# A change to a kernel

A Trainium2 kernel in raw Bass. Each change is traced through the code before it is run; then its result is given, and at the end why.

## The inputs

From the reference program:

~~~python
D_MODEL = 1024
BATCH = 1
SEQ = 128
DEPTH = 2
DEC_BATCH = 1
DEC_SEQ = 256
PAST_LEN = 128
GRID_W = 64
N_MIXERS = 2
N_HGRN_LAYERS = (DEPTH + 1) // 2
N_ATTN_LAYERS = DEPTH // 2
HGRN_HEADS = D_MODEL // 128
HGRN_DK = D_MODEL // HGRN_HEADS
HGRN_DV = D_MODEL // HGRN_HEADS
HGRN_CHUNK = 32
DIFF_HEADS = 8
DIFF_QK_DIM = D_MODEL // (2 * DIFF_HEADS)
DIFF_V_DIM = D_MODEL // DIFF_HEADS
ROPE_THETA = 10000.0
Q_BLOCK = 128
MOE_GROUPS = 4
MOE_EXPERTS_PER_GROUP = 4
MOE_N_EXPERTS = MOE_GROUPS * MOE_EXPERTS_PER_GROUP
MOE_TOP_K = 2
MOE_D_FF = D_MODEL // 2
EPS = 1e-6
kernel_name = "hybrid_hgrn2_diffattn_hmoe_diffusion_step"
~~~

The reference program's inputs, by name, type and shape:

~~~text
x_prompt: float32 [1, 128, 1024]
x_sample: float32 [1, 256, 1024]
c: float32 [1, 1024]
cache_k: float32 [1, 1, 128, 8, 2, 64]
cache_v: float32 [1, 1, 128, 8, 128]
state_hgrn: float32 [1, 1, 2, 8, 128, 128]
c_ctx: float32 [1024]
norm_g: float32 [2, 2, 1024]
w_ada: float32 [2, 1024, 6144]
b_ada: float32 [2, 6144]
hgrn_w_in: float32 [1, 1024, 5120]
hgrn_lb_logits: float32 [1, 2, 1024]
hgrn_onorm_g: float32 [1, 128]
hgrn_w_out: float32 [1, 1024, 1024]
attn_w_qkv: float32 [1, 1024, 3072]
attn_qn_g: float32 [1, 64]
attn_kn_g: float32 [1, 64]
attn_lambda: float32 [1, 4, 64]
attn_subln_g: float32 [1, 128]
attn_w_out: float32 [1, 1024, 1024]
moe_w_group: float32 [2, 1024, 4]
moe_b_group: float32 [2, 4]
moe_w_expert: float32 [2, 1024, 16]
moe_b_expert: float32 [2, 16]
moe_w_gate: float32 [2, 16, 1024, 512]
moe_w_up: float32 [2, 16, 1024, 512]
moe_w_down: float32 [2, 16, 512, 1024]
~~~

## The kernel

This version passes the check below. Parts that the changes do not touch are left out, as marked.

~~~python
from contextlib import ExitStack
import numpy as np
import concourse.bass as bass
from concourse import mybir
ALU = mybir.AluOpType
ACT = mybir.ActivationFunctionType
F32 = mybir.dt.float32
I32 = mybir.dt.int32
U8 = mybir.dt.uint8
X_AXIS = mybir.AxisListType.X
P = 128
D = 1024
KC = D // P
T = 3
TOK = T * P
HEADS = 8
LEVELS = 7
PAIRED = 5
EXPERTS = 16
GROUPS = 4
SLOTS = 64
PAIRS = EXPERTS // 2
DFF = 512
EPS = 1e-6
DQK = 64
GRID_W = 64
# ... lines 27 to 39 stand in the diff
N_CONST = const_layout()
def shape_constants():
    c = np.zeros((P, N_CONST), np.float32)
    def put(name, a):
        lo, hi = CONST[name]
        c[:, lo:hi] = np.asarray(a, np.float32).reshape(P, hi - lo)
# ... lines 46 to 48 left out
    put("iota", np.tile(i % SLOTS, (P, 1)))
# ... lines 50 to 52 left out
    half = DQK // 2
    inv = (np.float32(10000.0) ** (-np.arange(0, half, 2, dtype=np.float32) / np.float32(half))).astype(np.float32)
    rope = np.zeros((P, 2, 2, 2, 2, half // 2), np.float64)
    for t in range(2):
        pos = t * P + i
        for rc, coord in enumerate((pos // GRID_W, pos % GRID_W)):
            ang = (coord.astype(np.float32)[:, None] * inv).astype(np.float32).astype(np.float64)
            rope[:, t, 0, rc, 0] = rope[:, t, 0, rc, 1] = np.cos(ang)
            rope[:, t, 1, rc, 0] = -np.sin(ang)
            rope[:, t, 1, rc, 1] = np.sin(ang)
# ... lines 63 to 68 stand in the diff
        half_block = 1 << n
        same = s // (2 * half_block) == t // (2 * half_block)
        masks[:, n] = same & (s // half_block % 2 == 0) & (t // half_block % 2 == 1)
# ... lines 72 to 76 left out
class Chain:
    def __init__(self, eng, sem):
        self.eng, self.sem, self.n, self.turn = eng, sem, 0, 0
    def __call__(self, ins):
        self.n += 1
        ins.then_inc(self.sem, 1)
        self.eng.wait_ge(self.sem, self.turn + self.n)
def trunk(nc, a, out):
    with ExitStack() as ctx:
# ... lines 86 to 89 left out
        ring = [sb(f"ring{s}", [P, 4096]) for s in range(RING)]
        x = sb("x", [P, T, D])
        xn = sb("xn", [P, T, D])
        uT = sb("uT", [P, KC, TOK])
        gates = sb("gates", [P, 2, D])
# ... lines 95 to 113 left out
        bank = [ctx.enter_context(nc.psum_tensor(f"bank{b}", [P, 512], F32)) for b in range(8)]
        def const(name):
            return con[:, CONST[name][0]:CONST[name][1]]
        ident, tri, iota, ones = const("ident"), const("tri"), const("iota"), const("ones")
        selcol = const("selcol")
        rope = const("rope").rearrange("p (t s n) -> p t s n", t=2, s=2)
        def cols(slot):
# ... lines 121 to 128 stand in the diff
        phase = sem("phase")
        x_in, mask_in, small_in, c_in, late_in = sem("x_in"), sem("mask_in"), sem("small_in"), sem("c_in"), sem("late_in")
        c_ready, c_sigmoid, zeroed = sem("c_ready"), sem("c_sigmoid"), sem("zeroed")
        small_T = sem("small_T")
        signals = dict(
# ... lines 134 to 138 left out
            uT_act=("uT_act", 0, 12), oT_act=("uT_act", 4, 12), uT2_act=("uT_act", 8, 12),
            uT_dve=("uT_dve", 0, 12), oT_dve=("uT_dve", 4, 12), uT2_dve=("uT_dve", 8, 12),
# ... lines 141 to 154 stand in the diff
        def need(eng, n, name, count):
            _, before, each = signals[name]
            eng.wait_ge(S[n][name], count + before + n * each)
# ... lines 158 to 170 left out
            def t(name, shape, dt=F32):
                return sb("hg_" + name, shape, dt, stack)
# ... lines 173 to 178 left out
        def attn_memory(stack):
            def t(name, shape, dt=F32):
                return sb("at_" + name, shape, dt, stack)
            return dict(raw=t("raw", [P, 2, 512]), qT=t("qT", [P, HEADS, T, P]), kT=t("kT", [P, HEADS, 4, P]),
                        v=t("v", [P, T + 1, D]))
# ... lines 184 to 201 stand in the diff
        AT["ck"] = xn[:, 2, :]
        at_tmp = uT[:, :, :].rearrange("p k t -> p (k t)")
        AT["rt"] = AT["raw"][:, 0, :]
# ... lines 205 to 210 stand in the diff
        def passes(eng, n):
            eng.wait_ge(S[n]["passes_ready"], 1)
            return eng.value_load(MOE["npass"][0:1, 0:1], min_val=1, max_val=6)
        def expert_passes(eng, n, before, body, after=None):
            def whole(p, base):
                before(p)
                body(0, base, True, False)
                with eng.Fori(1, PAIRS - 1) as i:
# ... lines 219 to 225 stand in the diff
                with eng.Fori(1, count) as p:
                    whole(p, p * PAIRS)
            return count
        block = ctx.enter_context(nc.Block())
        @block.sync
        def _(sp):
            def ada(n, slot, blk, turn):
                if not isinstance(turn, int) or turn > 0:
                    sp.wait_ge(used[n][slot], turn)
                src = a["w_ada"][n].rearrange("(p k) (b n) -> p k b n", k=KC, b=12)
                sp.dma_start(cols(slot), src[:, :, blk, :]).then_inc(full[n][slot], 16)
            def block512(n, slot, w, blk, turn):
                sp.wait_ge(used[n][slot], turn)
                src = w.rearrange("(k p) (b n) -> p k b n", p=P, n=512)
                sp.dma_start(cols(slot), src[:, :, blk, :]).then_inc(full[n][slot], 16)
            def head(h, slot, turn):
                if not isinstance(turn, int) or turn > 0:
                    sp.wait_ge(used[0][slot], turn)
                src = a["hgrn_w_in"][0].rearrange("(k p) (f h n) -> p k f h n", p=P, f=5, h=HEADS)
                for f in range(4):
                    sp.dma_start(head_cols(slot)[:, :, f, :], src[:, :, f, h, :]).then_inc(full[0][slot], 16)
            def experts(n):
                def body(i, it, first, last):
# ... lines 249 to 256 stand in the diff
            sp.dma_start(x_rows[:, 0, :], a["x_prompt"][0]).then_inc(x_in, 16)
            sp.dma_start(x_rows[:, 1:3, :], a["x_sample"][0].rearrange("(t p) d -> p t d", p=P)).then_inc(x_in, 16)
            for blk in range(4):
                ada(0, blk, blk, 0)
            sp.dma_start(masks[:, :, :].rearrange("p n t -> p (n t)"), a["const_mask"]).then_inc(mask_in, 16)
            sp.dma_start(HG["s0"][:, :, :], a["state_hgrn"][0, 0].rearrange("n h p v -> p (n h) v")).then_inc(hg["states_in"], 16)
# ... lines 263 to 275 left out
            count = experts(0)
            for b in range(4):
                sp.wait_ge(used[0][b], count * PAIRS + uses_before[0][b])
                ada(1, b, b, 0)
            for b in range(2):
                sp.wait_ge(used[0][4 + b], count * PAIRS + uses_before[0][4 + b])
                src = a["attn_w_qkv"][0].rearrange("(k p) (b n) -> p k b n", p=P, n=512)
                sp.dma_start(cols(4 + b), src[:, :, b, :]).then_inc(full[1][4 + b], 16)
            for b in range(4):
                block512(1, b, a["attn_w_qkv"][0], 2 + b, 1)
            for b, (slot, turn) in enumerate(((4, 1), (5, 1), (0, 2), (1, 2), (2, 2), (3, 2), (4, 2), (5, 2))):
# ... lines 287 to 294 stand in the diff
        @block.tensor
        def _(pe):
            mm = nc.tensor.matmul
            def ada_block(n, slot, turn, to):
                pe.wait_ge(full[n][slot], 16 * (turn + 1))
# ... lines 300 to 304 left out
            def turn_mod(n, blk, raw, b, to, count):
# ... lines 306 to 308 left out
                last.then_inc(S[n]["mod_T"], 1)
# ... lines 310 to 321 left out
            def gate(n, raw, which):
                for q in range(4):
                    need(pe, n, "diag", 4 * which + q + 1)
                    mm(bank[q][:, :], ones, raw[:, q % 2, :], start=True, stop=True).then_inc(S[n]["gate_mm"], 1)
            def to_features(n, src, ready, count, name, banks=(0, 1, 2, 3)):
# ... lines 327 to 330 left out
                else:
                    pe.wait_ge(ready, count)
                for k in range(KC):
# ... lines 334 to 338 left out
                    last.then_inc(S[n][done], 1)
            def w_out(n):
                need(pe, n, "oT_act", 4)
                need(pe, n, "oT_dve", 4)
                for half in range(2):
                    pe.wait_ge(full[n][4 + half], full_before[n][4])
                    for t in range(T):
# ... lines 346 to 351 left out
                        last.then_inc(S[n]["out_mm"], 1)
                    nc.tensor.drain().then_inc(used[n][4 + half], 1)
            def experts(n):
# ... lines 355 to 361 left out
                last.then_inc(s["logit_mm"], 1)
# ... lines 363 to 373 left out
                    last = nc.tensor.transpose(bank[5][:, 20 * t:20 * t + 20], m["lT"][:, t * P:(t + 1) * P],
                                               ident[0:20, 0:20])
# ... lines 376 to 382 left out
                need(pe, n, "h_act", 3)
                need(pe, n, "h_dve", 3)
                pe.wait_ge(s["passes_ready"], 1)
                def full_slot(slot, it):
                    pe.wait_ge(full[n][slot], it * 16 + (full_before[n][slot] + 16))
# ... lines 388 to 394 stand in the diff
                                      m["h"][:, t, (4 * half + k) * P:(4 * half + k + 1) * P],
                                      m["g"][:, t, :, :], start=(t == 0), stop=(t == T - 1))
                    last.then_inc(s["gathered"], 1)
                def gate_up(e, part, it):
                    slot = 2 * e + part
                    full_slot(slot, it)
                    for k in range(KC):
                        for g in range(2):
                            last = mm(bank[2 + e][64 * g:64 * g + 64, 256 * part:256 * part + 256],
                                      m["xe"][:, k, 64 * e:64 * e + 64],
# ... lines 405 to 433 stand in the diff
                        if half == 0:
                            last.then_inc(s["oe_mm"], 1)
# ... lines 436 to 460 stand in the diff
                    pe.wait_ge(s["hT_ready"], it + 1)
                    down(it)
                def before(p):
# ... lines 464 to 473 stand in the diff
            pe.wait_ge(c_ready, 1)
            raw = HG["raw"]
            modulation(0, raw, [(b, b, 0) for b in range(4)])
            to_features(0, xn, "xn_ready", T, "x")
            def proj(h, b, turn, part):
                w = head_cols(4 + b)
                if part == 0:
                    pe.wait_ge(full[0][4 + b], turn * 64 + 64)
                if part < 6:
                    f = (0, 2, 3)[part // 2]
                    to = bank[part // 2]
                    if part % 2 == 0:
                        pe.wait_ge((hg["q_ready"], hg["zf_ready"], hg["zb_ready"])[part // 2], h)
# ... lines 487 to 505 left out
            def blocks3(to, lhs, rhs, size):
                for t in range(T):
                    for g in range(P // size):
                        here = slice(t * P + g * size, t * P + (g + 1) * size)
# ... lines 510 to 519 left out
            def scan(h, b, turn, following, before):
# ... lines 521 to 565 left out
                for t, (sf, sbk) in ((1, (HG["s0"][:, h, :], HG["s1"][:, 1, :])),
                                     (2, (HG["s1"][:, 0, :], HG["s0"][:, h + HEADS, :]))):
                    to, here = bank[7][:, t * P:(t + 1) * P], slice(t * P, (t + 1) * P)
# ... lines 569 to 616 left out
            def turn_heads(m):
# ... lines 618 to 620 left out
                src = AT["kp"][:, (m // 3) % 2, :] if m >= 6 and m % 3 == 0 else AT["sq"][:, m % 2, :]
# ... lines 622 to 702 left out
        def _(act):
            A = nc.scalar.activation
            def squares(n, name):
                for t in range(T):
                    A(xn[:, t, :], x[:, t, :], ACT.Square, accum_out=stat[:, 0, t:t + 1]).then_inc(S[n][name], 1)
            def root(n, ready, name, count=T, row=1):
                need(act, n, ready, 1)
                A(stat[:, 2, 0:count], stat[:, row, 0:count], ACT.Sqrt).then_inc(S[n][name], 1)
            def modulate(n, done, name, banks=(0, 1, 2, 3)):
                for k in range(0, KC, 2):
# ... lines 713 to 716 left out
                    last.then_inc(S[n][name], 1)
            def raw_out(n, raw, b, to, slot, uses, turned):
# ... lines 719 to 721 left out
                A(raw[:, b, :], bank[to][:, :], ACT.Copy).then_inc(S[n]["mod_raw"], 1)
            def gate_out(n, base, banks=(0, 1, 2, 3)):
                for c in range(2):
                    for half in range(2):
                        q = 2 * c + half
                        need(act, n, "gate_mm", base + q + 1)
                        A(gates[:, c, 512 * half:512 * half + 512], bank[banks[q]][:, :], ACT.Copy)\
                            .then_inc(S[n]["gate_ready"], 1)
            def turned_out(n):
                for k in range(0, KC, 2):
                    need(act, n, "oT_done", k + 1)
                    A(uT[:, k, :], bank[k % 4][:, 0:TOK], ACT.Identity, scale=head_gain[:, n:n + 1])\
                        .then_inc(S[n]["oT_act"], 1)
            def experts(n):
                s, m = S[n], MOE
                squares(n, "squares2")
                root(n, "mean2", "root2")
# ... lines 739 to 745 stand in the diff
                A(m["t4"][:, 6, :, :], m["t4"][:, 5, :, :], ACT.Exp).then_inc(s["expert_exp"], 1)
# ... lines 747 to 757 stand in the diff
                        rows(it + 1)
                    act.wait_ge(s["hT_done"], it + 1)
# ... lines 760 to 770 stand in the diff
            act.dma_start(small_rows[0:32, :], a["norm_g"].rearrange("l n (k p) -> (l n k) p", p=P)).then_inc(small_in, 16)
            act.dma_start(bias_rows[:, :], a["b_ada"].rearrange("l (k p) -> (l k) p", p=P)).then_inc(small_in, 16)
# ... lines 773 to 783 left out
            A(c_sig[:, :, :], c_raw[:, :, :], ACT.Sigmoid).then_inc(c_sigmoid, 1)
# ... lines 785 to 791 left out
            def head_out(h, b, heads_done):
# ... lines 793 to 795 left out
                A(HG["q"][:, b, :], bank[0][:, 0:TOK], ACT.Copy).then_inc(hg["q_ready"], 1)
                act.wait_ge(hg["qzz"], h * 3 + 2)
                A(HG["ff"][:, b, :], bank[1][:, 0:TOK], ACT.Sigmoid)
                A(HG["kf"][:, b, :], bank[1][:, 0:TOK], ACT.Sigmoid, scale=-1.0).then_inc(hg["zf_ready"], 1)
                act.wait_ge(hg["qzz"], h * 3 + 3)
                A(HG["fb"][:, b, :], bank[2][:, 0:TOK], ACT.Sigmoid)
                A(HG["kb"][:, b, :], bank[2][:, 0:TOK], ACT.Sigmoid, scale=-1.0).then_inc(hg["zb_ready"], 1)
            def rest_out(h, b, turn):
                act.wait_ge(hg["kbT"], h + 1)
                A(HG["kbT"][:, :, :], bank[6][:, :], ACT.Copy).then_inc(hg["kbT_ready"], 1)
# ... lines 806 to 840 left out
            for b in range(18):
# ... lines 842 to 851 left out
                if 1 <= b <= 12:
                    m = b - 1
                    part, rest = divmod(m, 6)
                    half, t = divmod(rest, T)
                    act.wait_ge(at["turned"], m + 1)
                    dst = AT["qT"] if part == 0 else AT["kT"]
# ... lines 858 to 910 left out
        def _(dve):
# ... lines 912 to 923 left out
            def block_columns(n, blk, to, count):
                need(dve, n, "mod_T", count)
                here = (bass.ds(blk, 1) if not isinstance(blk, int) else slice(blk, blk + 1))
# ... lines 927 to 936 left out
            def gate_diagonals(n, raw, part, which):
                need(dve, n, "mod_cols", 12)
                need(dve, n, "mod_T", 12)
                for q in range(4):
# ... lines 941 to 943 left out
                    v.tensor_tensor(raw[:, q % 2, :].rearrange("p (j m) -> p j m", j=4),
                                    ident.unsqueeze(1).broadcast_to([P, 4, P]),
                                    parts[:, part, 4 * half:4 * half + 4, c].unsqueeze(2).broadcast_to([P, 4, P]),
                                    ALU.mult).then_inc(S[n]["diag"], 1)
            def modulate(n, done, name):
                for k in range(1, KC, 2):
# ... lines 950 to 953 left out
                    last.then_inc(S[n][name], 1)
            def turned_out(n):
                for k in range(1, KC, 2):
                    need(dve, n, "oT_done", k + 1)
                    v.tensor_scalar(uT[:, k, :], bank[k % 4][:, 0:TOK], head_gain[:, n:n + 1], None, ALU.mult)\
                        .then_inc(S[n]["oT_dve"], 1)
            def update_x(n, tmp):
                for m in range(6):
                    half, t = divmod(m, T)
                    c = 0 if t == 0 else 1
                    here = slice(512 * half, 512 * half + 512)
# ... lines 965 to 968 left out
                    v.tensor_tensor(x[:, t, here], x[:, t, here], tmp[:, m % 2, :], ALU.add).then_inc(S[n]["x_updated"], 1)
            def head_mean(n, sums):
                v.tensor_scalar(stat[:, 1, 0:24], sums, 1.0 / P, EPS, ALU.mult, ALU.add).then_inc(S[n]["o_mean"], 1)
# ... lines 972 to 976 left out
            def head_norm_end(n, done):
                need(dve, n, "o_root", 1)
                own(v.reciprocal(stat[:, 0, 0:24], stat[:, 2, 0:24]))
                for t in range(T):
                    o = xn[:, t, :].rearrange("p (h d) -> p h d", h=HEADS)
                    r = stat[:, 0, 8 * t:8 * t + 8].unsqueeze(2).broadcast_to([P, HEADS, P])
                    ins = v.tensor_tensor(o, o, r, ALU.mult)
                    if done is not None:
                        ins.then_inc(done, 1)
                    else:
                        own(ins)
            def experts(n):
# ... lines 989 to 1003 stand in the diff
                first = const("first").unsqueeze(1).broadcast_to([P, T, 4])
                def b4(a1):
                    return a1.unsqueeze(2).broadcast_to([P, T, 4])
                def first_of(values, top, to, tmp, tmp1):
                    own(v.tensor_tensor(t4[:, tmp, :, :], values, b4(top), ALU.is_equal))
# ... lines 1009 to 1013 left out
                v.tensor_tensor(t4[:, 0, :, :], gl, b4(t1[:, 0, :]), ALU.subtract).then_inc(s["group_centred"], 1)
# ... lines 1015 to 1019 left out
                own(v.tensor_reduce(t4[:, 4, :, :], t16[:, :, :, :], X_AXIS, ALU.add))
                es = t4[:, 4, :, :]
                own(v.tensor_reduce(t1[:, 2, :], es, X_AXIS, ALU.max))
                v.tensor_tensor(t4[:, 5, :, :], es, b4(t1[:, 2, :]), ALU.subtract).then_inc(s["expert_centred"], 1)
                first_of(es, t1[:, 2, :], 7, 3, 1)
# ... lines 1025 to 1044 stand in the diff
                own(v.scalar_tensor_tensor(m["r"][:, :, 0:16], m["sel"][:, :, :], -NOT_HERE, rank, ALU.mult, ALU.add))
                own(v.tensor_scalar(m["r"][:, :, 0:16], m["r"][:, :, 0:16], NOT_HERE, None, ALU.add))
                own(v.tensor_reduce(m["nf"][:, 0:1], bank[6][:, 48:64], X_AXIS, ALU.max))
                own(v.tensor_scalar(m["nf"][:, 1:6], const("over"), m["nf"][:, 0:1], None, ALU.is_lt))
                own(v.tensor_reduce(m["nf"][:, 6:7], m["nf"][:, 1:6], X_AXIS, ALU.add))
                own(v.tensor_scalar(m["nf"][:, 7:8], m["nf"][:, 6:7], 1.0, None, ALU.add))
                v.tensor_copy(m["npass"][:, :], m["nf"][:, 7:8]).then_inc(s["passes_ready"], 1)
                def onehots(pair):
                    for t in range(T):
                        rr = m["r"][:, t, bass.ds(pair * 2, 2)]
# ... lines 1055 to 1115 stand in the diff
                .then_inc(c_ready, 1)
            own(v.memset(HG["att"][:, :], 0.0))
            dve.wait_ge(small_T, 1)
# ... lines 1119 to 1132 left out
            def scan(h, b, turn, before):
                kf, ff, q = HG["kf"][:, b, :], HG["ff"][:, b, :], HG["q"][:, b, :]
                tf, qaf = HG["tf"], HG["qaf"]
                dve.wait_ge(used[0][4 + b], turn + 1)
                dve.wait_ge(hg["o_done"], h)
                v.tensor_copy(HG["v"][:, b, :, :], bank[3][:, 0:TOK].rearrange("p (t n) -> p t n", t=T)).then_inc(hg["v_ready"], 1)
# ... lines 1139 to 1142 left out
                def total(n):
                    pair = tot[n - 1].rearrange("p (b two) -> p b two", two=2)
                    v.tensor_tensor(tot[n], pair[:, :, 0], pair[:, :, 1], ALU.mult).then_inc(hg["totals"], 1)
# ... lines 1146 to 1149 left out
                for n in range(LEVELS):
# ... lines 1151 to 1158 left out
                    pair = tot[n].rearrange("p (b two) -> p b two", two=2)
# ... lines 1160 to 1200 left out
            for m in range(6):
                half, t = divmod(m, T)
                here = xn[:, t, 512 * half:512 * half + 512]
# ... lines 1204 to 1230 left out
            for b in range(12):
                part, rest = divmod(b, 6)
# ... lines 1233 to 1319 left out
        def _(pool):
            g = nc.gpsimd
            def scan(h, b):
# ... lines 1323 to 1325 left out
                g.tensor_tensor(HG["kd"][:, :], HG["kf"][:, b, :], kb, ALU.add).then_inc(hg["kd"], 1)
                g.tensor_tensor(HG["qab"][:, :], q, fb, ALU.mult).then_inc(hg["qa_b"], 1)
                tot, lo = fb, 0
                for n in range(LEVELS):
# ... lines 1330 to 1334 left out
                    pair = tot.rearrange("p (b two) -> p b two", two=2)
# ... lines 1336 to 1339 left out
                    g.tensor_tensor(qv[:, :, 0, :], qv[:, :, 0, :],
                                    pair[:, :, 1].unsqueeze(2).broadcast_to([P, blocks, half]), ALU.mult)
                    g.tensor_tensor(kv[:, :, 1, :], kv[:, :, 1, :],
                                    pair[:, :, 0].unsqueeze(2).broadcast_to([P, blocks, half]), ALU.mult)\
                        .then_inc(hg["qa_b"], 1)
                    tot, lo = new, lo + blocks
# ... lines 1346 to 1354 stand in the diff
        "moe_w_gate", "moe_w_up", "moe_w_down"]
_OUTS = [("y_prompt", (1, P, D)), ("y_sample", (1, 2 * P, D)), ("new_k", (1, 1, P, HEADS, 2, DQK)),
# ... lines 1357 to 1365 left out
    data.update(const_f=const_f, const_mask=const_mask)
# ... lines 1367 to 1376 left out
~~~

## The check

Each version is built for the chip and then run in the instruction-level simulator with its race detector on. The run must end, and the outputs must be finite and agree with the reference within bounds. A version can fail by a data race, a semaphore race, a deadlock, NaN or inf, wrong values, a read of memory that it has not written, or a refusal by the build. The simulator fills memory that was never written with NaN and refuses most reads of bytes that still belong to an earlier tile.

## Change 1, to the kernel above

~~~diff
--- before.py
+++ after.py
@@ -27,13 +27,14 @@
 LAYER_IDX = 1
 LAM_INIT = 0.8 - 0.6 * float(np.exp(-0.3 * LAYER_IDX))
 NOT_HERE = 1000.0
+PLACED = 8 + 2 * T
 RING = 6
 COND = [(0, 0, 1), (1, 1, 3)]
 CONST = {}
 def const_layout():
     at = 0
     for name, n in (("ident", P), ("tri", P), ("iota", P), ("ones", P), ("selcol", 2),
-                    ("rope", 2 * 2 * DQK), ("over", 5), ("first", 4), ("pad", 1)):
+                    ("rope", 2 * 2 * DQK), ("over", 5), ("first", 4), ("base", EXPERTS), ("pad", 1)):
         CONST[name] = (at, at + n)
         at += n
     return at
@@ -63,6 +64,7 @@
     put("rope", rope)
     put("over", np.tile(np.arange(1, 6) * SLOTS, (P, 1)))
     put("first", np.tile([4, 3, 2, 1], (P, 1)))
+    put("base", np.tile(np.arange(EXPERTS) * SLOTS, (P, 1)))
     masks = np.zeros((P, 2 * LEVELS + 1, P), np.uint8)
     s, t = i[:, None], i[None, :]
     for n in range(LEVELS):
@@ -121,8 +123,8 @@
             return ring[slot][:, :].rearrange("p (k n) -> p k n", k=KC)
         def head_cols(slot):
             return ring[slot][:, :].rearrange("p (k f n) -> p k f n", k=KC, f=4)
-        def down_cols(slot):
-            return ring[slot][:, :].rearrange("p (k n) -> p k n", k=4)
+        def down_rows(slot):
+            return ring[slot][:, :].rearrange("p (g j n) -> p g j n", g=2, j=2)
         full = [[sem(f"full{n}_{s}") for s in range(RING)] for n in range(2)]
         used = [[sem(f"used{n}_{s}") for s in range(RING)] for n in range(2)]
         own_dve = [sem(f"own_dve{n}") for n in range(2)]
@@ -141,14 +143,15 @@
             mod_raw=("mod_raw", 0, 12), mod_T=("mod_T", 0, 12),
             mod_cols=("mod_cols", 0, 12), mod_ready=("mod_ready", 0, 2), diag=("diag", 0, 8),
             gate_mm=("gate_mm", 0, 8), gate_ready=("gate_ready", 0, 8), out_mm=("out_mm", 0, 6),
-            x_updated=("x_updated", 0, 12), logit_mm=("logit_mm", 0, 1), logit_biased=("logit_biased", 0, 1),
+            x_updated=("x_updated", 0, 6), logit_mm=("logit_mm", 0, 1), logit_biased=("logit_biased", 0, 1),
             logit_T=("logit_T", 0, 1), group_centred=("group_centred", 0, 1), group_exp=("group_exp", 0, 1),
             expert_centred=("expert_centred", 0, 1), expert_exp=("expert_exp", 0, 1), selected=("selected", 0, 1),
             rank_mm=("rank_mm", 0, 1), h_T=("h_T", 0, 6), h_act=("h_act", 0, 3), h_dve=("h_dve", 0, 3))
         shared = {name: sem(name) for name in sorted({v[0] for v in signals.values()})}
         S = [{k: sem(f"{k}{n}") for k in (
-            "passes_ready", "onehot", "oe_mm", "shifted", "weighted", "gathered", "xe_act", "xe_dve", "silu",
-            "h_ready", "wt_done", "wc_ready", "hT_done", "hT_ready", "oe_ready", "y_ready", "acc_done",
+            "passes_ready", "onehot", "oe_mm", "shifted", "gathered", "xe_act", "xe_dve", "silu",
+            "h_ready", "hT_done", "hT_ready", "oe_ready", "oe_out", "all_out", "rows0", "rows1", "rows2",
+            "scaled", "placed", "added",
         )} for n in range(2)]
         for n in range(2):
             S[n].update({name: shared[v[0]] for name, v in signals.items()})
@@ -184,18 +187,23 @@
         def moe_memory(stack):
             def t(name, shape, dt=F32):
                 return sb("moe_" + name, shape, dt, stack)
-            return dict(h=t("h", [P, T, D]), acc=t("acc", [P, T, D]), lT=t("lT", [20, TOK]), lg=t("lg", [P, T, 20]),
-                        r=t("r", [P, T, EXPERTS + 2]), w=t("w", [P, T, EXPERTS + 2]), sel=t("sel", [P, T, EXPERTS]),
+            return dict(h=t("h", [P, T, D]), own=t("own", [P, T, D]), lT=t("lT", [20, TOK]), lg=t("lg", [P, T, 20]),
+                        r=t("r", [P, T, EXPERTS + 2]), sel=t("sel", [P, T, EXPERTS]),
+                        sel2=t("sel2", [P, 2, T, EXPERTS]), place=t("place", [P, 2, T, EXPERTS]),
+                        rank=t("rank", [P, 2, T]), first_row=t("first_row", [P, 2, T]), pw=t("pw", [P, 2, T]),
+                        here=t("here", [P, 2, T]), below=t("below", [P, 2, T]), rowf=t("rowf", [P, 2, T]),
+                        row=t("row", [P, 2, T], I32), hw=t("hw", [P, 2, T]), flag=t("flag", [P, 1]),
                         t4=t("t4", [P, 12, T, 4]), t16=t("t16", [P, T, 4, 4]), t1=t("t1", [P, 8, T]),
                         npass=t("npass", [P, 1], I32), nf=t("nf", [P, 8]),
-                        g=t("g", [P, T, 2, SLOTS]), gw=t("gw", [P, T, 2, SLOTS]), xe=t("xe", [P, KC, P]),
+                        g=t("g", [P, T, 2, SLOTS]), xe=t("xe", [P, KC, P]),
                         sg=t("sg", [P, 2, 256]), hh=t("hh", [P, 2, 256]), hT=t("hT", [P, 2, 2, P]),
-                        oe=t("oe", [P, 2, 512]), wc=t("wc", [P, TOK]))
+                        oe=t("oe", [P, 2, 512]))
         mem = {}
         for key, make in (("hgrn", hgrn_memory), ("attn", attn_memory), ("moe0", moe_memory)):
             with ExitStack() as stack:
                 mem[key] = make(stack)
         mem["moe1"] = mem["moe0"]
+        expert_rows = [nc.dram_tensor(f"expert_rows{n}", (EXPERTS, SLOTS, D), F32, kind="Internal").ap() for n in range(2)]
         HG, AT, MOE = mem["hgrn"], mem["attn"], mem["moe0"]
         AT["sq"] = xn[:, 0, :].rearrange("p (b n) -> p b n", b=2)
         AT["kp"] = xn[:, 1, :].rearrange("p (b n) -> p b n", b=2)
@@ -205,6 +213,8 @@
         AT["probs"] = at_tmp[:, 0:1536].rearrange("p (b c n) -> p b c n", b=2, c=2)
         AT["a"] = at_tmp[:, 1536:2304].rearrange("p (b n) -> p b n", b=2)
         AT["aT"] = at_tmp[:, 2304:3072].rearrange("p (b n) -> p b n", b=2)
+        def permuted(t, half):
+            return MOE["h"][:, t, :].rearrange("p (k j q) -> p j q k", k=KC, j=KC)[:, 4 * half:4 * half + 4, :, :]
         def meet(eng, n):
             eng.drain().then_inc(phase, 1)
             eng.wait_ge(phase, 4 * (n + 1))
@@ -219,7 +229,7 @@
                     body(i, base + i, False, False)
                 body(PAIRS - 1, base + (PAIRS - 1), False, True)
                 if after is not None:
-                    after(base + (PAIRS - 1))
+                    after(p)
             whole(0, 0)
             count = passes(eng, n)
             with eng.If(count > 1):
@@ -249,8 +259,11 @@
                     for slot, (name, e) in enumerate((("moe_w_gate", 0), ("moe_w_up", 0), ("moe_w_gate", 1),
                                                       ("moe_w_up", 1), ("moe_w_down", 0), ("moe_w_down", 1))):
                         sp.wait_ge(used[n][slot], it + uses_before[n][slot])
-                        src = a[name][n, 2 * i + e].rearrange("(k p) n -> p k n", p=P)
-                        dst = cols(slot) if slot < 4 else down_cols(slot)
+                        w = a[name][n, 2 * i + e]
+                        if slot < 4:
+                            dst, src = cols(slot), w.rearrange("(p k) n -> p k n", k=KC)
+                        else:
+                            dst, src = down_rows(slot), w.rearrange("(g p j) n -> p g j n", g=2, j=2)
                         sp.dma_start(dst, src).then_inc(full[n][slot], 16)
                 return expert_passes(sp, n, lambda p: None, body)
             x_rows = x[:, :, :]
@@ -287,8 +300,8 @@
                 ada(1, slot, 4 + b, turn)
             for b in range(2):
                 block512(1, 4 + b, a["attn_w_out"][0], b, 3)
-            experts(1)
-            need(sp, 1, "x_updated", 12)
+            count = experts(1)
+            sp.wait_ge(S[1]["added"], count * T)
             sp.dma_start(out["y_prompt"][0], x_rows[:, 0, :]).then_inc(y_out, 16)
             sp.dma_start(out["y_sample"][0].rearrange("(t p) d -> p t d", p=P), x_rows[:, 1:3, :]).then_inc(y_out, 16)
             sp.wait_ge(y_out, 32)
@@ -388,7 +401,6 @@
                 def gather(half, it):
                     if half == 0:
                         pe.wait_ge(s["onehot"], it + 1)
-                        pe.wait_ge(s["wc_ready"], it)
                     for k in range(4):
                         for t in range(T):
                             last = mm(bank[half][:, k * P:(k + 1) * P],
@@ -405,29 +417,17 @@
                                       cols(slot)[:, k, 256 * g:256 * g + 256],
                                       start=(k == 0), stop=(k == KC - 1))
                     last.then_inc(used[n][slot], 1)
-                def combine(t, it):
-                    if t == 0:
-                        pe.wait_ge(s["wc_ready"], it + 1)
-                        pe.wait_ge(s["oe_ready"], it * 2 + 2)
-                    pe.wait_ge(s["acc_done"], it * 6 + 2 * t)
-                    for half in range(2):
-                        last = mm(bank[6 + half][:, :], m["wc"][:, t * P:(t + 1) * P], m["oe"][:, half, :],
-                                  start=True, stop=True)
-                    last.then_inc(s["y_ready"], 1)
-                def weighted():
-                    for t in range(T):
-                        last = nc.tensor.transpose(bank[0][:, t * P:(t + 1) * P], m["gw"][:, t, :, :], ident)
-                    last.then_inc(s["wt_done"], 1)
                 def down(it):
                     full_slot(4, it)
                     full_slot(5, it)
+                    pe.wait_ge(s["oe_ready"], it * 2)
                     for half in range(2):
                         for g in range(2):
                             for j in range(2):
                                 for e in range(2):
-                                    last = mm(bank[5 - half][64 * e:64 * e + 64, :],
+                                    last = mm(bank[5 + 2 * half][64 * e:64 * e + 64, :],
                                               m["hT"][:, e, j, 64 * g:64 * g + 64],
-                                              down_cols(4 + e)[:, 2 * g + j, 512 * half:512 * half + 512],
+                                              down_rows(4 + e)[:, g, j, 512 * half:512 * half + 512],
                                               start=(g == 0 and j == 0), stop=(g == 1 and j == 1))
                                     if half == 1 and g == 1 and j == 1:
                                         last.then_inc(used[n][4 + e], 1)
@@ -436,25 +436,17 @@
                 def body(i, it, first, last):
                     pe.wait_ge(s["xe_act"], it + 1)
                     pe.wait_ge(s["xe_dve"], it + 1)
-                    gate_up(0, 0, it)
-                    if not first:
-                        combine(0, it - 1)
-                    gate_up(0, 1, it)
-                    if not first:
-                        combine(1, it - 1)
-                    gate_up(1, 0, it)
-                    if not first:
-                        combine(2, it - 1)
-                    pe.wait_ge(s["weighted"], it + 1)
-                    weighted()
-                    gate_up(1, 1, it)
+                    for e in range(2):
+                        for part in range(2):
+                            gate_up(e, part, it)
                     if not last:
                         gather(0, it + 1)
                     pe.wait_ge(s["h_ready"], it * 2 + 2)
                     for e in range(2):
                         for j in range(2):
-                            turned = nc.tensor.transpose(bank[4][:, 256 * e + j * P:256 * e + (j + 1) * P],
-                                                         m["hh"][:, e, j * P:(j + 1) * P], ident)
+                            turned = nc.tensor.transpose(
+                                bank[4][:, 256 * e + j * P:256 * e + (j + 1) * P],
+                                m["hh"][:, e, :].rearrange("p (c two) -> p two c", two=2)[:, j, :], ident)
                     turned.then_inc(s["hT_done"], 1)
                     if not last:
                         gather(1, it + 1)
@@ -464,10 +456,7 @@
                     base = p * PAIRS
                     gather(0, base)
                     gather(1, base)
-                def after(it):
-                    for t in range(T):
-                        combine(t, it)
-                expert_passes(pe, n, before, body, after)
+                expert_passes(pe, n, before, body)
             pe.wait_ge(small_in, 48)
             nc.tensor.transpose(bank[4][:, 0:32], small_rows[:, :], ident[0:32, 0:32])
             nc.tensor.transpose(bank[4][:, 32:128], bias_rows[:, :], ident[0:96, 0:96]).then_inc(small_T, 1)
@@ -739,7 +728,8 @@
                 modulate(n, "xT2_done", "uT2_act")
                 for q in range(0, 6, 2):
                     need(act, n, "h_T", q + 1)
-                    A(m["h"][:, q // 2, 0:512], bank[q % 4][:, :], ACT.Copy).then_inc(s["h_act"], 1)
+                    A(permuted(q // 2, 0), bank[q % 4][:, :].rearrange("p (j q k) -> p j q k", j=4, k=KC), ACT.Copy)\
+                        .then_inc(s["h_act"], 1)
                 need(act, n, "group_centred", 1)
                 A(m["t4"][:, 1, :, :], m["t4"][:, 0, :, :], ACT.Exp).then_inc(s["group_exp"], 1)
                 need(act, n, "expert_centred", 1)
@@ -747,11 +737,10 @@
                 def rows(it):
                     act.wait_ge(s["gathered"], it * 2 + 1)
                     A(m["xe"][:, 0:4, :], bank[0][:, :], ACT.Copy).then_inc(s["xe_act"], 1)
+                def before(p):
+                    rows(p * PAIRS)
                 def body(i, it, first, last):
                     for e in range(2):
-                        if e == 1:
-                            act.wait_ge(s["wt_done"], it + 1)
-                            A(m["wc"][:, :], bank[0][:, 0:TOK], ACT.Copy).then_inc(s["wc_ready"], 1)
                         act.wait_ge(used[n][2 * e + 1], it + (uses_before[n][2 * e + 1] + 1))
                         A(m["sg"][:, e, :], bank[2 + e][:, 0:256], ACT.Silu).then_inc(s["silu"], 1)
                     if not last:
@@ -760,11 +749,23 @@
                     A(m["hT"][:, :, :, :].rearrange("p e j n -> p (e j n)"), bank[4][:, :], ACT.Copy)\
                         .then_inc(s["hT_ready"], 1)
                     act.wait_ge(s["oe_mm"], it + 1)
+                    if not isinstance(it, int) or it > 0:
+                        act.wait_ge(s["oe_out"], it * 16)
                     A(m["oe"][:, 0, :], bank[5][:, :], ACT.Copy).then_inc(s["oe_ready"], 1)
                     for slot in (4, 5):
                         act.wait_ge(used[n][slot], it + (uses_before[n][slot] + 1))
-                    A(m["oe"][:, 1, :], bank[4][:, :], ACT.Copy).then_inc(s["oe_ready"], 1)
-                expert_passes(act, n, lambda p: rows(p * PAIRS), body)
+                    A(m["oe"][:, 1, :], bank[7][:, :], ACT.Copy).then_inc(s["oe_ready"], 1)
+                    act.wait_ge(s["oe_ready"], it * 2 + 2)
+                    act.dma_start(expert_rows[n][bass.ds(i * 2, 2), :, :],
+                                  m["oe"][:, :, :].rearrange("p b n -> p (b n)")).then_inc(s["oe_out"], 16)
+                def after(p):
+                    act.wait_ge(s["oe_out"], p * (16 * PAIRS) + 16 * PAIRS)
+                    A(m["flag"][:, :], ones[:, 0:1], ACT.Copy).then_inc(s["all_out"], 1)
+                    for t in range(T):
+                        act.wait_ge((s["rows0"], s["rows1"], s["rows2"])[t], p * 32 + 32)
+                        A(m["own"][:, t, :], m["own"][:, t, :], ACT.Copy, scale=m["hw"][:, 0, t:t + 1])\
+                            .then_inc(s["scaled"], 1)
+                expert_passes(act, n, before, body, after)
             act.dma_start(c_raw[:, 0, :], a["c_ctx"].rearrange("(p k) -> p k", k=KC)).then_inc(c_in, 16)
             act.dma_start(c_raw[:, 1, :], a["c"][0].rearrange("(p k) -> p k", k=KC)).then_inc(c_in, 16)
             act.dma_start(con[:, :], a["const_f"]).then_inc(small_in, 16)
@@ -989,15 +990,14 @@
                 s, m = S[n], MOE
                 mean(n, "squares2", "mean2")
                 normalise(n, "root2", "xn2_ready")
-                own(v.memset(m["acc"][:, :, :], 0.0))
                 own(v.memset(m["r"][:, :, 16:18], NOT_HERE))
-                own(v.memset(m["w"][:, :, 16:18], 0.0))
                 modulate(n, "xT2_done", "uT2_dve")
                 need(dve, n, "logit_mm", 1)
                 v.tensor_scalar(m["lT"][:, :], bank[4][0:20, 0:TOK], br[:, n:n + 1], None, ALU.add).then_inc(s["logit_biased"], 1)
                 for q in range(1, 6, 2):
                     need(dve, n, "h_T", q + 1)
-                    v.tensor_copy(m["h"][:, q // 2, 512:1024], bank[q % 4][:, :]).then_inc(s["h_dve"], 1)
+                    v.tensor_copy(permuted(q // 2, 1), bank[q % 4][:, :].rearrange("p (j q k) -> p j q k", j=4, k=KC))\
+                        .then_inc(s["h_dve"], 1)
                 need(dve, n, "logit_T", 1)
                 own(v.tensor_copy(m["lg"][:, :, :], bank[5][:, 0:60].rearrange("p (t e) -> p t e", t=T)))
                 t4, t1, t16 = m["t4"], m["t1"], m["t16"]
@@ -1025,20 +1025,11 @@
                 own(v.scalar_tensor_tensor(t4[:, 8, :, :], t4[:, 7, :, :], -1e30, es, ALU.mult, ALU.add))
                 own(v.tensor_reduce(t1[:, 3, :], t4[:, 8, :, :], X_AXIS, ALU.max))
                 first_of(t4[:, 8, :, :], t1[:, 3, :], 9, 3, 1)
-                own(v.tensor_tensor(t4[:, 9, :, :], t4[:, 9, :, :], t4[:, 7, :, :], ALU.add))
-                need(dve, n, "group_exp", 1)
-                need(dve, n, "expert_exp", 1)
-                own(v.tensor_reduce(t1[:, 4, :], t4[:, 1, :, :], X_AXIS, ALU.add))
-                own(v.tensor_tensor(t4[:, 10, :, :], t4[:, 6, :, :], t4[:, 9, :, :], ALU.mult))
-                own(v.tensor_reduce(t1[:, 5, :], t4[:, 10, :, :], X_AXIS, ALU.add))
-                own(v.tensor_tensor(t1[:, 6, :], t1[:, 4, :], t1[:, 5, :], ALU.mult))
-                own(v.reciprocal(t1[:, 7, :], t1[:, 6, :]))
-                own(v.tensor_tensor(t4[:, 10, :, :], t4[:, 10, :, :], b4(t1[:, 7, :]), ALU.mult))
+                own(v.tensor_tensor(t4[:, 11, :, :], t4[:, 9, :, :], t4[:, 7, :, :], ALU.add))
                 for t in range(T):
                     g = t4[:, 2, t, :].unsqueeze(2).broadcast_to([P, 4, 4])
-                    for dst, src in ((m["w"], 10), (m["sel"], 9)):
-                        last = v.tensor_tensor(dst[:, t, 0:16].rearrange("p (g j) -> p g j", g=4), g,
-                                               t4[:, src, t, :].unsqueeze(1).broadcast_to([P, 4, 4]), ALU.mult)
+                    last = v.tensor_tensor(m["sel"][:, t, :].rearrange("p (g j) -> p g j", g=4), g,
+                                           t4[:, 11, t, :].unsqueeze(1).broadcast_to([P, 4, 4]), ALU.mult)
                 last.then_inc(s["selected"], 1)
                 need(dve, n, "rank_mm", 1)
                 rank = bank[6][:, 0:48].rearrange("p (t e) -> p t e", t=T)
@@ -1055,61 +1046,89 @@
                         last = v.tensor_tensor(m["g"][:, t, :, :], iota[:, 0:SLOTS].unsqueeze(1).broadcast_to([P, 2, SLOTS]),
                                                rr.unsqueeze(2).broadcast_to([P, 2, SLOTS]), ALU.is_equal)
                     last.then_inc(s["onehot"], 1)
-                def weights(pair, it):
-                    dve.wait_ge(s["onehot"], it + 1)
-                    for t in range(T):
-                        ww = m["w"][:, t, bass.ds(pair * 2, 2)]
-                        last = v.tensor_tensor(m["gw"][:, t, :, :], m["g"][:, t, :, :],
-                                               ww.unsqueeze(2).broadcast_to([P, 2, SLOTS]), ALU.mult)
-                    last.then_inc(s["weighted"], 1)
+                def places():
+                    need(dve, n, "group_exp", 1)
+                    need(dve, n, "expert_exp", 1)
+                    own(v.tensor_reduce(t1[:, 4, :], t4[:, 1, :, :], X_AXIS, ALU.add))
+                    own(v.tensor_tensor(t4[:, 10, :, :], t4[:, 6, :, :], t4[:, 11, :, :], ALU.mult))
+                    own(v.tensor_reduce(t1[:, 5, :], t4[:, 10, :, :], X_AXIS, ALU.add))
+                    own(v.tensor_tensor(t1[:, 6, :], t1[:, 4, :], t1[:, 5, :], ALU.mult))
+                    own(v.reciprocal(t1[:, 7, :], t1[:, 6, :]))
+                    own(v.tensor_tensor(t4[:, 10, :, :], t4[:, 10, :, :], b4(t1[:, 7, :]), ALU.mult))
+                    for j, onehot in ((0, 7), (1, 9)):
+                        for t in range(T):
+                            own(v.tensor_tensor(m["sel2"][:, j, t, :].rearrange("p (g j) -> p g j", g=4),
+                                                t4[:, 2, t, :].unsqueeze(2).broadcast_to([P, 4, 4]),
+                                                t4[:, onehot, t, :].unsqueeze(1).broadcast_to([P, 4, 4]), ALU.mult))
+                    for j in range(2):
+                        own(v.tensor_tensor(m["place"][:, j, :, :], m["sel2"][:, j, :, :], m["r"][:, :, 0:16], ALU.mult))
+                    own(v.tensor_reduce(m["rank"][:, :, :], m["place"][:, :, :, :], X_AXIS, ALU.add))
+                    base = const("base").unsqueeze(1).broadcast_to([P, T, EXPERTS])
+                    for j in range(2):
+                        own(v.tensor_tensor(m["place"][:, j, :, :], m["sel2"][:, j, :, :], base, ALU.mult))
+                    own(v.tensor_reduce(m["first_row"][:, :, :], m["place"][:, :, :, :], X_AXIS, ALU.add))
+                    for j, onehot in ((0, 7), (1, 9)):
+                        own(v.tensor_tensor(t4[:, 3, :, :], t4[:, 10, :, :], t4[:, onehot, :, :], ALU.mult))
+                        own(v.tensor_reduce(m["pw"][:, j, :], t4[:, 3, :, :], X_AXIS, ALU.add))
+                def rows_of_pass(p):
+                    turn = [0]
+                    def then(ins):
+                        turn[0] += 1
+                        ins.then_inc(s["placed"], 1)
+                        dve.wait_ge(s["placed"], p * PLACED + turn[0])
+                    flat = {k: m[k][:, :, :].rearrange("p j t -> p (j t)")
+                            for k in ("rank", "first_row", "pw", "here", "below", "rowf", "row", "hw")}
+                    if not isinstance(p, int):
+                        v.tensor_scalar(flat["rank"], flat["rank"], float(SLOTS), None, ALU.subtract)\
+                            .then_inc(s["shifted"], 1)
+                        dve.wait_ge(s["shifted"], p * 2)
+                    then(v.tensor_scalar(flat["here"], flat["rank"], 0.0, None, ALU.is_ge))
+                    then(v.tensor_scalar(flat["below"], flat["rank"], float(SLOTS), None, ALU.is_lt))
+                    then(v.tensor_tensor(flat["here"], flat["here"], flat["below"], ALU.mult))
+                    then(v.tensor_tensor(flat["hw"], flat["pw"], flat["here"], ALU.mult))
+                    then(v.tensor_tensor(flat["rowf"], flat["rank"], flat["first_row"], ALU.add))
+                    then(v.tensor_tensor(flat["rowf"], flat["rowf"], flat["here"], ALU.mult))
+                    then(v.tensor_copy(flat["row"], flat["rowf"]))
+                    then(v.tensor_copy(flat["below"], flat["hw"]))
                 def rows(it):
                     dve.wait_ge(s["gathered"], it * 2 + 2)
                     v.tensor_copy(m["xe"][:, 4:8, :], bank[1][:, :].rearrange("p (k n) -> p k n", k=4)).then_inc(s["xe_dve"], 1)
+                at_pass = [0]
                 def before(p):
                     if not isinstance(p, int):
                         v.tensor_scalar(m["r"][:, :, 0:16], m["r"][:, :, 0:16], float(SLOTS), None, ALU.subtract)\
                             .then_inc(s["shifted"], 1)
-                        dve.wait_ge(s["shifted"], p)
+                        dve.wait_ge(s["shifted"], p * 2 - 1)
+                    at_pass[0] = p
                     onehots(0)
                     rows(p * PAIRS)
-                def accumulate(t, it):
-                    dve.wait_ge(s["y_ready"], it * 3 + (t + 1))
-                    for half in range(2):
-                        here = m["acc"][:, t, 512 * half:512 * half + 512]
-                        v.tensor_tensor(here, here, bank[6 + half][:, :], ALU.add).then_inc(s["acc_done"], 1)
                 def body(i, it, first, last):
-                    weights(i, it)
                     if not last:
-                        dve.wait_ge(s["weighted"], it + 1)
                         onehots(i + 1)
+                    if first:
+                        if isinstance(it, int):
+                            places()
+                        rows_of_pass(at_pass[0])
                     for e in range(2):
-                        if e == 1:
-                            if not first:
-                                accumulate(2, it - 1)
-                            dve.wait_ge(s["wt_done"], it + 1)
-                        elif not first:
-                            accumulate(0, it - 1)
                         dve.wait_ge(used[n][2 * e + 1], it + (uses_before[n][2 * e + 1] + 1))
                         dve.wait_ge(s["silu"], it * 2 + (e + 1))
                         v.tensor_tensor(m["hh"][:, e, :], m["sg"][:, e, :], bank[2 + e][:, 256:512], ALU.mult)\
                             .then_inc(s["h_ready"], 1)
-                        if e == 0 and not first:
-                            accumulate(1, it - 1)
                     if not last:
                         rows(it + 1)
-                def after(it):
+                def after(p):
                     for t in range(T):
-                        accumulate(t, it)
+                        c = 0 if t == 0 else 1
+                        other = xn[:, t, :]
+                        dve.wait_ge(s["scaled"], p * T + (t + 1))
+                        v.scalar_tensor_tensor(other, other, m["hw"][:, 1, t:t + 1], m["own"][:, t, :],
+                                               ALU.mult, ALU.add).then_inc(s["placed"], 1)
+                        dve.wait_ge(s["placed"], p * PLACED + (9 + 2 * t))
+                        v.tensor_tensor(other, other, gates[:, c, :], ALU.mult).then_inc(s["placed"], 1)
+                        dve.wait_ge(s["placed"], p * PLACED + (10 + 2 * t))
+                        v.tensor_tensor(x[:, t, :], x[:, t, :], other, ALU.add).then_inc(s["added"], 1)
                 count = expert_passes(dve, n, before, body, after)
-                dve.wait_ge(s["acc_done"], count * (6 * PAIRS))
-                for t in range(T):
-                    c = 0 if t == 0 else 1
-                    for half in range(2):
-                        here = slice(512 * half, 512 * half + 512)
-                        own(v.tensor_tensor(m["acc"][:, t, here], m["acc"][:, t, here], gates[:, c, here], ALU.mult))
-                        v.tensor_tensor(x[:, t, here], x[:, t, here], m["acc"][:, t, here], ALU.add)\
-                            .then_inc(s["x_updated"], 1)
-                need(dve, n, "x_updated", 12)
+                dve.wait_ge(s["added"], count * T)
             own(v.memset(cT[:, :, :], 0.0))
             dve.wait_ge(c_sigmoid, 1)
             v.tensor_tensor(cT[:, :, 0:2].rearrange("p k c -> p c k"), c_raw[:, :, :], c_sig[:, :, :], ALU.mult)\
@@ -1346,9 +1365,29 @@
             with pool.Fori(0, 4) as i:
                 scan(i * 2, 0)
                 scan(i * 2 + 1, 1)
+            def experts(n):
+                s, m = S[n], MOE
+                table = expert_rows[n].rearrange("e c d -> (e c) d")
+                def collect(p):
+                    pool.wait_ge(s["placed"], p * PLACED + 8)
+                    g.tensor_copy(m["flag"][:, 0:1], m["below"][:, 0, 0:1])
+                    pool.wait_ge(s["all_out"], p + 1)
+                    g.tensor_copy(m["flag"][:, 0:1], m["below"][:, 0, 0:1])
+                    for t in range(T):
+                        for j, to in ((0, m["own"]), (1, xn)):
+                            g.indirect_dma_start(to[:, t, :], None, table,
+                                                 bass.IndirectOffsetOnAxis(ap=m["row"][:, j, t:t + 1], axis=0))\
+                                .then_inc((s["rows0"], s["rows1"], s["rows2"])[t], 16)
+                collect(0)
+                count = passes(pool, n)
+                with pool.If(count > 1):
+                    with pool.Fori(1, count) as p:
+                        collect(p)
             meet(pool, 0)
+            experts(0)
             meet(pool, 1)
             meet(pool, 2)
+            experts(1)
 _INS = ["x_prompt", "x_sample", "c", "cache_k", "cache_v", "state_hgrn", "c_ctx", "norm_g", "w_ada", "b_ada",
         "hgrn_w_in", "hgrn_onorm_g", "hgrn_w_out", "attn_w_qkv", "attn_qn_g", "attn_kn_g",
         "attn_lambda", "attn_subln_g", "attn_w_out", "moe_w_group", "moe_b_group", "moe_w_expert", "moe_b_expert",
~~~

### Trace

1. Hunks in order.
 - Constants: `PLACED = 14`, and `base`, 16 columns added to `con`.
 - Views and signals: `down_rows`; `x_updated` stride 12 becomes 6; new semaphores `oe_out`, `all_out`, `rows0..2`, `scaled`, `placed`, `added`.
 - Memory: `acc`, `w`, `gw`, `wc` leave; `own`, `sel2`, `place`, `rank`, `row`, `hw`, `flag` and others come; DRAM `expert_rows[n]` (16, 64, 1024).
 - `permuted` view of `h`; `after(p)` replaces `after(it)`.
 - SP: weights regrouped as `(p k)` and `(g p j)`; final wait on `added`.
 - PE: `combine` and `weighted` go; `down` writes banks 5 and 7; the `hh` transposes read with stride 2.
 - ACT: `oe` stored to DRAM; `flag` written; `own` scaled.
 - DVE: `places`, `rows_of_pass`, `after`; `weights` and `accumulate` go.
 - Pool: `experts` with `flag` copies and six indirect gathers per pass.

2. Does the feature permutation agree? Weight row f = 8p+k sits at partition p, chunk k. The bank column for feature 512·half+128j+8q+k goes to `h` position 128k+16(4·half+j)+q. That p is 16(4·half+j)+q, and 8p+k = 128(4·half+j)+8q+k. It matches. For down, row 256g+2p+j meets `hh` column 2c+j of half g, placed in `hT[:, e, j, 64*g:64*g+64]`. It matches.

3. Is `g` overwritten under PE? `onehots(i + 1)` follows `rows(it)`, which did `dve.wait_ge(s["gathered"], it * 2 + 2)`, so both gathers of it have ended. At it=0 and it=7 the same wait stands. PE's gather of it+1 waits `onehot >= it+2`. Closed by those two waits.

4. Does `xe` change under `gate_up`? ACT's `rows(it + 1)` waits `gathered >= 2(it+1)+1`, incremented by `gather(0, it+1)`, issued after all four `gate_up` calls. The TensorE page states that matmuls start and complete in program order. DVE's half waits one count higher. Closed.

5. PSUM banks. `down(it)` begins with `pe.wait_ge(s["oe_ready"], it * 2)`, so banks 5 and 7 of trip it-1 have been copied: 0 at it=0, 2 at it=1, 14 at it=7. Bank 4 is rewritten by transposes only after PE has passed `hT_ready >= it` in the earlier trip. ACT reads bank 5 after `oe_mm`, while PE works in bank 7; different banks. ACT's read of bank 7 waits on both `used[n][4]` and `used[n][5]`. Bank 2 at it+1 is protected by `h_ready >= 2it+2`. The `start` flags for e=0 and e=1 lie on different 32-partition quadrants, so no group clears another's bits.

6. `oe` and DRAM. ACT waits `oe_out >= 16·it` before `oe[:, 0, :]`, so the last store has landed; only one store is in flight. The store waits `oe_ready >= 2it+2`. `after(p)` waits 128p+128, that is 128 after pass 0 and 256 after pass 1. All 1024 rows are written in each pass (8 pairs × 128). Tokens not in the pass have `here` 0, hence row 0, which was written. No unwritten read arises. In pass p+1 the stores come after ACT waited on all three `rows` semaphores, so they cannot run under pass p's gathers.

7. Shape of the store: destination [2, 64, 1024], source [128, 1024]. Both hold 131072 elements in the same order. The Trainium skill does not say whether the builder demands equal ranks; this remains a small risk.

8. `placed` counts. `rows_of_pass` increments 8 times, waiting 14p+1 to 14p+8; `after` adds 2 for each t with waits 14p+9, 14p+10, up to 14p+14. Pass 1 starts from 14. `shifted` is 1 then 2 for p=1, 3 then 4 for p=2; the waits are 2p-1 and 2p. `scaled` waits 3p+t+1. `rows` waits 32p+32, the full sum of two gathers, so neither partial count passes. `added` ends at 3·count, and SP and DVE wait for that. All agree.

9. Are `row` and `hw` rewritten too early? DVE reaches pass p+1 after `scaled`, which follows the gathers' completion and ACT's read of `hw[:, 0, ...]`. `xn` at pass 0: the transposes that read it ended before `xT2_done`, which DVE passed long before `placed` 8. At pass p+1 Pool's gathers follow `placed >= 14p+22`, behind DVE's last read of `xn[:, 2, :]` on the same FIFO queue. Closed.

10. `flag`, a single [P, 1] tile. Its accesses: ACT in `after(p)`: `A(m["flag"][:, :], ones[:, 0:1], ACT.Copy).then_inc(s["all_out"], 1)`. Pool in `collect(p)`: a copy to `m["flag"][:, 0:1]` after `placed >= 14p+8`, then `pool.wait_ge(s["all_out"], p + 1)`, then a second copy to the same bytes. The second copy is ordered behind ACT's write by `all_out`. What orders the first?

11. Pass 0 by hand. `placed` reaches 8 in DVE's first trip, and Pool may then write `flag`. That copy carries no `then_inc`. ACT writes `flag` after its eighth store, `oe_out >= 128`. ACT's waits on the way are `gathered`, `used`, `hT_done`, `oe_mm`, `oe_ready`, `oe_out`: increments from PE, ACT and DMA. None descends from Pool in pass 0; Pool's first increments in `experts` are the gathers' `rows` counts, issued after `all_out`. So nothing places Pool's first copy before ACT's write. Nor does ACT's write precede it, since `placed` 8 comes from DVE alone. Both are writes to the same 4 bytes in each of 128 partitions.

12. Could another path order them? `meet(pool, 0)` lies before both, `meet(pool, 1)` after both. `passes(pool, n)` comes after `collect(0)`. No edge exists. The values written to `flag` are never used, so results are unaffected, but the architecture page calls unsynchronised access by two engines to the same memory a hazard, and the check reports unordered accesses. The same pair recurs in each pass and in layer 1.

13. Remaining places, briefly. `x_updated` with stride 6 fits the six increments of `update_x`; the waits hidden in left-out lines cannot be checked. `places` runs after `need(dve, n, "expert_exp", 1)` and reads `r` before it is shifted. `t4` row 11 replaces row 9 for the sum, so rows 7 and 9 keep the separate one-hots. Growth of the `moe` tensors in SBUF is negative on balance, since `gw`, `wc` and `w` leave.

14. Weighing: arithmetic, counts, banks and DRAM order hold. The single pair without any ordering that these steps found is Pool's first `flag` copy against ACT's `flag` write, present on every schedule as an unordered write pair and met in layer 0. The shape of the store is a lesser risk of a refusal. The forecast is a data race on `flag`.

Verdict before the run: it fails with a data race (chance of passing: 24 in 100).

### Result

The version failed with a data race.

~~~text
RaceCondition: Single-core race (core 0)
WRITE(moe_flag) without proper synchronization with prior op WRITE(moe_flag) which is Pool instruction #193, but this WRITE is only synchronized with Pool instructions through #192.
Prior Instruction I-8798 :  PL TensorCopy wait:S[placed0]>=8 out=[dt.float32@moe_flag_set:[[1, 128], [1, 1]]] in=[dt.float32@moe_below_set:[[6, 128], [1, 1]]] 
Current Instruction I-5459 : ACT Activation wait:S[oe_out0]>=128 out=[dt.float32@moe_flag_set:[[1, 128], [1, 1]]] in=[dt.float32@con_set+384:[[796, 128], [1, 1]], 0, 1, 0] func=ActivationFunctionType.Copy  update:S[all_out0]++1
~~~

## Trying a fix

Steps 10 and 11 found it: the prior write is Pool's first `flag` copy in `collect(0)` (I-8798, #193, `placed0` >= 8); the current one is ACT's (I-5459, `oe_out0` >= 128), which knows Pool only through #192. Neither copy's value is used, and both lack `then_inc`, so both go; the two waits stay.

~~~diff
--- before.py
+++ after.py
@@ -1371,7 +1371,5 @@
                 def collect(p):
                     pool.wait_ge(s["placed"], p * PLACED + 8)
-                    g.tensor_copy(m["flag"][:, 0:1], m["below"][:, 0, 0:1])
                     pool.wait_ge(s["all_out"], p + 1)
-                    g.tensor_copy(m["flag"][:, 0:1], m["below"][:, 0, 0:1])
                     for t in range(T):
                         for j, to in ((0, m["own"]), (1, xn)):
~~~

Only ACT now touches `flag`, and Pool no longer reads `below`, so DVE's rewrite in a later pass needs no edge from Pool. The six gathers still follow `placed` >= 14p+8 and `all_out` >= p+1; every count stays. What remains is whether two waits directly before `indirect_dma_start` suffice for the race detector, and whatever the first race hid in the gathers, the row store or the later passes. The edges traced there hold, so a pass is likelier than not. Chance of passing: 77 in 100.

The patched version passed the check.

The run confirms that both Pool copies can go while the two waits stay and every count holds; the patched version was not run on a chip. The patch cures the fault: `flag` has one writing engine left. It gives up no part of the change. No run tested dropping either copy alone. DVE's copy of `hw` into `below` now has no printed reader, and only its count in `placed` serves.

## Why change 1 failed

The rule behind the message is that a write must be synchronised with a prior write of another engine to the same bytes, whether or not the value is read. Before the change there was no `flag`, and Pool's printed lines issued nothing between its calls of `meet`.

On a chip the outputs would not change through this pair: `flag` is written but no printed line reads it. The architecture page calls unsynchronised access a hazard, but here the bytes are dead.

The trace in hindsight. The forecast before the first run was right. Steps 10 to 12 decided it, and they hold: they name both `flag` writes, show that Pool's first copy carries no increment, and search ACT's waits for one descending from Pool. The passing run bears out the recounts it rests on, among them 14 for `PLACED` and 128 for `oe_out`.

The result settles step 7's doubt, since the failing version built and ran as far as this race, and the patched version passed with the same store. Step 14's "single pair without any ordering" left `flag` cases untested, among them Pool's second copy of pass p against ACT's write of pass p+1, joined only through the gathers issued behind the copy. Pool's reads of `below` in pass p against DVE's rewrite of it in pass p+1 are a like case, which step 9 passed over when it asked about `row` and `hw` alone. The patched version has no such copies, so its run does not say whether those pairs were ordered. Step 9's account of `xn` at pass 0 and step 13's `x_updated` fit rest partly on left-out lines.

To carry over. When a change lets two engines access the same bytes, list every access and check that semaphores, directly or through a chain, order each cross-engine pair in which at least one access writes, even when the value is never used.
